# A change to a kernel

A Trainium2 kernel in raw Bass. Each change is traced through the code before it is run; then its result is given, and at the end why.

## The inputs

From the reference program:

~~~python
D_MODEL = 2048
BATCH = 1
SEQ = 256
DEPTH = 1
GRID_W = 64
CTX_LEN = 256
Q_BLOCK = 128
HEAD_DIM = 128
BRANCH_W = 512
N_BRANCHES = 4
MIX_W = N_BRANCHES * BRANCH_W
A_HEADS = 4
A_KV_HEADS = 2
B_HEADS = 4
NA_KH = 8
NA_KW = 16
C_HEADS = 4
C_KV_HEADS = 2
WINDOW = 128
D_HEADS = 4
MLA_KV_RANK = 512
MLA_NOPE = 128
MLA_ROPE = 64
MLA_V = 128
MLA_QK = MLA_NOPE + MLA_ROPE
ROPE_THETA = 10000.0
EPS = 1e-6
IN_SPLITS = (
    A_HEADS * HEAD_DIM, A_KV_HEADS * HEAD_DIM, A_KV_HEADS * HEAD_DIM, BRANCH_W,
    B_HEADS * HEAD_DIM, B_HEADS * HEAD_DIM, B_HEADS * HEAD_DIM, BRANCH_W,
    C_HEADS * HEAD_DIM, C_KV_HEADS * HEAD_DIM, C_KV_HEADS * HEAD_DIM, BRANCH_W,
    D_HEADS * MLA_QK, MLA_KV_RANK, MLA_ROPE, BRANCH_W,
)
IN_COLS = sum(IN_SPLITS)
PLE_DIM = 256
SSM_HEAD_DIM = 64
SSM_INNER = D_MODEL
SSM_HEADS = SSM_INNER // SSM_HEAD_DIM
SSM_GROUPS = 4
SSM_STATE = 128
SSM_CONV = 4
SSM_CHUNK = 128
SSM_HPG = SSM_HEADS // SSM_GROUPS
ATT_HEAD_DIM = 64
FFN_CONV = 3
def setup_inputs(seed=0):
    out = dict(first_inputs(seed))
    for name, value in second_inputs(seed + 1).items():
        if name != "x":
            out[name + "_2"] = value
    return out
def setup_inputs(seed=0):
    import zlib
    import numpy as np
    out = dict(_drawn_inputs(seed))
    spreads = {}
    factors = {'ctx': 3.539,
     'norm_g': 8.0,
     'b_ada': 8.0,
     'a_q_g': 8.0,
     'a_k_g': 8.0,
     'b_q_g': 8.0,
     'b_k_g': 8.0,
     'b_rpb': 8.0,
     'c_q_g': 8.0,
     'c_k_g': 8.0,
     'c_sink': 8.0,
     'd_q_g': 8.0,
     'd_k_g': 8.0,
     'd_kv_g': 8.0,
     'd_w_uk': 6.962,
     'attn_norm_g_2': 3.142,
     'conv_b_2': 28.072,
     'd_skip_2': 200.0,
     'ssm_norm_g_2': 37.776,
     'q_norm_g_2': 67.683,
     'k_norm_g_2': 8.0,
     'sinks_2': 200.0,
     'ffn_norm_g_2': 13.317,
     'ffn_conv_b_2': 13.267,
     'ple_norm_g_2': 200.0,
     'ple_post_g_2': 200.0}
    for name, (base, spread) in spreads.items():
        noise = np.random.default_rng([zlib.crc32(name.encode()), seed]).standard_normal(out[name].shape)
        drawn = base * np.exp(spread * noise) if base else spread * noise
        out[name] = __import__('jax').numpy.asarray(drawn.astype(out[name].dtype))
    for name, factor in factors.items():
        out[name] = (out[name] * factor).astype(out[name].dtype)
    return out
~~~

## The kernel

This version passes the check below. Parts that the changes do not touch are left out, as marked.

~~~python
from contextlib import ExitStack
import numpy as np
import concourse.bass as bass
from concourse import mybir
F32 = mybir.dt.float32
FR = mybir.dt.float32r
I32 = mybir.dt.int32
ALU = mybir.AluOpType
ACT = mybir.ActivationFunctionType
AX = mybir.AxisListType.X
P = 128
D = 2048
# ... lines 13 to 62 left out
class Chain:
    def __init__(self, eng, sem):
        self.eng, self.sem, self.n, self.extra = eng, sem, 0, None
    def __call__(self, ins):
        ins.then_inc(self.sem, 1)
        self.n += 1
        self.eng.wait_ge(self.sem, self.n if self.extra is None else self.extra + self.n)
# ... lines 70 to 77 left out
def build(nc, a, out):
    ctx = ExitStack()
    with ctx:
# ... lines 81 to 94 left out
        ST = at("st", 52576, [P, 632])
# ... lines 96 to 115 left out
        PT = at("probs_t", 15360, [P, 2, 512])
        BM = at("bias_mask", 33792, [P, NT, 4, 4, 64])
        O1 = at("o1", 16384, [P, NT, D])
# ... lines 119 to 177 left out
        bank = [ctx.enter_context(nc.psum_tensor(f"bank{i}", [P, 512], F32)) for i in range(8)]
# ... lines 179 to 199 left out
        tile_used = sem("tile_used")
# ... lines 201 to 208 left out
        xn_ready = sem("xn_ready")
# ... lines 210 to 215 left out
        pv_done = sem("pv_done")
        o_done = sem("o_done")
# ... lines 218 to 246 left out
        g_ready, e_ready, ff_ready, ff_hi, ff_lo = (sem("ffn_g"), sem("ffn_exp"), sem("ffn_product"),
                                                    sem("ffn_hi"), sem("ffn_lo"))
        z_done = sem("z_done")
        qk_ready = sem("qk_ready")
        kdup_ready = sem("k_dup_ready")
        y_scaled = sem("y_scaled")
        s_bb = sem("mod_cols_ready")
        s_tabh = sem("tables_heads")
        dt_rows, dt_t = sem("dt_rows"), sem("dt_transposed")
        s_dq, s_dqr, kd_ready = sem("d_query_squares"), sem("d_query_rstd"), sem("d_keys_ready")
        s_uv = sem("values_low_tokens")
        s_mr = sem("swa_mask")
        s_p, s_pg, s_out = sem("p_loaded"), sem("ple_gain"), sem("out_stored")
        s_ps, s_pr = sem("pe_stored"), sem("pe_reloaded")
        block = ctx.enter_context(nc.Block())
        N_IN1, J_IN1 = 0, 8
        N_KV, J_KV = N_IN1 + 15 * 8, J_IN1 + 15
        N_O1, J_O1 = N_KV + 4, J_KV + 2
        N_IN2, J_IN2 = N_O1 + 32, J_O1 + 4
        N_O2, J_O2 = N_IN2 + 16 * 8 + 1, J_IN2 + 17
        N_PP, J_PP = N_O2 + 64, J_O2 + 4
        N_UP, J_UP = N_PP + 4, J_PP + 4
        N_DN, J_DN = N_UP + 22 * 8, J_UP + 22
        N_PG, J_PG = N_DN + 4 * 22, J_DN + 4
        N_END = N_PG + 32
        R_X, R_KV, R_O1, R_IN2, R_O2, R_PP, R_UP, R_PG = 0, 16, 20, 28, 36, 52, 53, 61
        TILES, LAST = [], {}
        def banks_of(j):
            return bank[0:4] if j % 2 == 0 else bank[4:8]
        SEG_BY_ACT = (5, 8, 11, 14)
        def score_bank(u):
            return bank[u % 2] if u < 32 else bank[(0, 1, 6, 7)[u % 4]]
        def pt_copies(u, by_dve):
            dve = sum(v <= u for v in PT_BY_DVE)
            return dve if by_dve else u + 1 - dve
        def kv_banks(j):
            return banks_of(j + 1)
        N_ADA = 64
        MOD_COLS = {16 * i + 15: i for i in range(3)}
        X_ROUND = {16 * (k // 4) + 16 + k % 4: k for k in range(12)}
        X_TURN = {14: (0,), 15: (1,), 17: (2,), 18: (3,), 31: (4, 5), 32: (6, 7), 47: (8, 9), 48: (10, 11)}
        IN1_LOAD = {16 * (k // 2) + (8, 10)[k % 2]: k for k in range(6)}
        IN1_SPLIT = {16 * (k // 2) + 13 + k % 2: k for k in range(6)}
        IN1_TILE = {16 * (k // 2) + (23, 31)[k % 2]: k for k in range(6)}
        IN1_ORDER = [(jj, g) for jj in range(15) for g in range(8)]
        def ada_tile(n):
            part, i, g = n // 8 % 2, n // 16, n % 8
            return a["w_ada"][256 * g:256 * g + 256, part * D + i * W:part * D + (i + 1) * W]
        GATE_AT = {n: (g,) for g, n in enumerate([10, 12, 14, 16] + list(range(32, 48)) + [56, 58, 60, 62]
                                                 + list(range(64, 72)))}
        PP_BANKS = ((0, 1), (2, 3), (0, 1), (7, 4))
# ... lines 298 to 304 stand in the diff
            if phase == "in1":
                return [[(a["w_in"], 256 * g, 2, c, w) for g in range(8)] for c, w, _, _ in JOBS1]
            if phase == "kv":
                return [[(a[x], 256 * g, 2, 0, 512) for g in range(2)] for x in ("d_w_uk", "d_w_uv")]
            if phase == "o1":
                return [[(a["w_out"], 256 * g, 2, c, 512) for g in range(8)] for c in range(0, D, 512)]
            if phase == "in2":
                return [[(a["w_in_2"], 0, 16, c, w)] if w == 32 else
                        [(a["w_in_2"], 256 * g, 2, c, w) for g in range(8)] for c, w, _ in JOBS2]
            if phase == "o2":
                return [[(a["w_out_2"], 256 * g, 2, c, 512) for g in range(16)] for c in range(0, D, 512)]
            if phase == "dn":
                return [[(a["w_down_2"], 256 * g, 2, c, 512) for g in range(22)] for c in range(0, D, 512)]
            if phase == "pp":
                return [[(a["w_ple_proj_2"], 0, 2, c, 512)] for c in range(0, D, 512)]
            if phase == "pg":
                return [[(a["w_ple_gate_2"], 256 * g, 2, c, 512) for g in range(8)] for c in range(0, D, 512)]
        def floats(tile):
            return tile[2] * tile[4]
        IN1_T, KV_T, O1_T, IN2_T, O2_T, DN_T, PP_T, PG_T = (tiles_of(x) for x in
                                                            ("in1", "kv", "o1", "in2", "o2", "dn", "pp", "pg"))
        for n, (jj, g) in enumerate(IN1_ORDER):
            TILES.append(floats(IN1_T[jj][g]))
            if g == 7:
                LAST[n] = J_IN1 + jj
        for first, jobs in ((N_KV, KV_T), (N_O1, O1_T),
                            (N_IN2, IN2_T), (N_O2, O2_T), (N_PP, PP_T), (N_UP, [[(0, 0, 2, 0, W)] * 8] * 22),
# ... lines 332 to 347 left out
        OCOL = {"A": 0, "B": 512, "C": 1024, "D": 1536}
# ... lines 349 to 351 left out
        MX, NM, SM, RS, ES = (ST[:, o:o + 16].rearrange("p (r n) -> p r n", r=4) for o in (240, 256, 272, 288, 304))
# ... lines 353 to 358 left out
        def value1(m, h, blk):
            j = h * KVH[m] // 4
            if m == "D":
                return vd((blk + 2) % 4)[:, j * P:(j + 1) * P]
            if blk < 2:
                return PC[:, blk, PCC[m] + KVH[m] * P + j * P:PCC[m] + KVH[m] * P + (j + 1) * P]
            c = COL[m] + 512 + KVH[m] * P + j * P
            return PX[:, blk - 2, c:c + P]
        def key_rows(m, j, blk, lo, n):
            if m == "D":
                return kd((blk + 2) % 4)[:, j, lo:lo + n]
            if blk < 2:
                return PC[:, blk, PCC[m] + j * P + lo:PCC[m] + j * P + lo + n]
            c = COL[m] + 512 + j * P + lo
            return PX[:, blk - 2, c:c + n]
# ... lines 374 to 378 left out
        def key_cols(m, j):
            return O1[:, j, OCOL["D"]:OCOL["D"] + 512] if m == "C" else KTD[:, j, :] if m == "D" else KT[:, j, :]
# ... lines 381 to 383 left out
        def key_group(m, j, lo, n, dst):
            return [key_rows(m, j, blk, lo, n) for blk in range(4)], dst
# ... lines 386 to 423 left out
        def row_rounds(src, gain, base):
            return [([src[:, t, (2 * r + i) * P:(2 * r + i + 1) * P] for i in range(2) for t in range(NT)],
                     [(256 * i, 256 * i + 256, COLS[:, gain + 2 * r + i:gain + 2 * r + i + 1], None) for i in range(2)]
                     if gain is not None else [(0, 512, None, None)], base + 512 * r)
                    for r in range(src.shape[2] // 256)]
        ROUNDS = {
# ... lines 430 to 432 left out
            R_KV: [([PX[:, t, CKV + k * P:CKV + (k + 1) * P] for t in range(NT)]
                    + [PC[:, t, 2048 + k * P:2048 + (k + 1) * P] for t in range(NT)],
                    [(0, 512, COLS[:, 104 + k:105 + k], None)], 512 * k) for k in range(4)],
            R_O1: row_rounds(O1, None, 0),
            R_IN2: row_rounds(H, 16, 4096),
            R_O2: row_rounds(Y, 64, 0) + row_rounds(Q2, None, 4096),
            R_UP: norm_rounds(32),
            R_PG: row_rounds(H, 48, 0),
            R_PP: row_rounds(PIN, None, 0),
# ... lines 442 to 500 left out
        def _(g):
# ... lines 502 to 507 left out
            def roots(col, n, size, ready=None):
                if ready is None:
# ... lines 510 to 540 left out
            g.wait_ge(xl_ready, R_KV)
# ... lines 542 to 575 left out
            g.wait_ge(o_done, 32)
# ... lines 577 to 611 left out
        def _(act):
# ... lines 613 to 623 left out
            def phase(first, end, copy_out, later=None, moving=None, begin=None):
                for n in range(begin or first + 2, end + 2):
                    if moving is not None and n - 2 - first < len(ROUNDS[moving]):
                        one_round(moving, n - 2 - first)
# ... lines 628 to 634 left out
            def rounds(first):
                for k in range(len(ROUNDS[first])):
                    one_round(first, k)
            def one_round(first, k):
                r, (_, pieces, place) = first + k, ROUNDS[first][k]
                act.wait_ge(tr, r + 1)
                if pieces[0][3] is not None and r % 2 == 1:
                    if r >= 2:
                        act.wait_ge(xl_ready, r - 1)
                    for c0, c1, scale, shift in pieces:
                        ins = nc.scalar.activation(TMP[:, 1, c0:c1], round_bank(r)[:, c0:c1], ACT.Identity, scale=scale,
                                                   bias=shift)
                    own(ins)
                    copy(XH[:, place:place + 512], TMP[:, 1, :]).then_inc(xh_ready, 1)
                    return
                for c0, c1, scale, shift in pieces:
                    dst, src = (PXH if first == R_PP else XH)[:, place + c0:place + c1], round_bank(r)[:, c0:c1]
                    if scale is None:
                        ins = copy(dst, src)
                    elif shift is None:
                        ins = nc.scalar.activation(dst, src, ACT.Copy, scale=scale)
                    else:
                        ins = nc.scalar.activation(dst, src, ACT.Identity, scale=scale, bias=shift)
                ins.then_inc(xh_ready, 1)
# ... lines 659 to 763 left out
            def attend1(first, end, begun=False):
                if not begun:
                    prob1(first)
                for u in range(first, end):
                    if u + 1 < end:
                        prob1(u + 1)
                    copy_pt(u, PT)
                    if 2 <= u <= 5:
                        one_round(R_KV, u - 2)
# ... lines 773 to 778 left out
            def out_kv(j):
                if j == J_KV:
                    act.wait_ge(o_done, 8)
# ... lines 782 to 801 left out
            def later_o1(j, back):
                job_squares(J_O1, JUNK)(j, back)
                if back in (5, 7):
                    one_round(R_IN2, 2 * (j - J_O1) + back // 7)
            phase(N_O1, N_IN2, gate_rows, later_o1, R_O1)
# ... lines 807 to 870 left out
            one_round(R_IN2, 6)
            one_round(R_IN2, 7)
# ... lines 873 to 951 left out
            def later_o2(j, back):
                job_squares(J_O2, JUNK)(j, back)
                if j == J_O2 and back == 5:
                    one_round(R_PP, 0)
# ... lines 956 to 961 left out
            phase(N_O2, N_PP, lambda j: None, later_o2, R_O2)
# ... lines 963 to 1021 left out
            one_round(R_PG, 7)
            act.wait_ge(s_pr, 16)
            for t in range(NT):
                split(N_PG + 5 + t)
                ins = nc.scalar.activation(JUNK[:, :], PE_[:, t, :], ACT.Square, accum_out=ST[:, 34 + t:35 + t])
                if t == 0:
                    own(ins)
            ins.then_inc(sums, 1)
            act.wait_ge(rstd, 15)
            own(nc.scalar.activation(ST[:, 42:44], ST[:, 40:42], ACT.Copy, scale=0.5))
            def out_pg(j):
                if j > J_PG:
                    act.wait_ge(evac, j)
                for t in range(NT):
                    ins = nc.scalar.activation(SG[:, t, :], banks_of(j)[t][:, :], ACT.Tanh, scale=ST[:, 42 + t:43 + t])
                ins.then_inc(se_exp, 1)
            phase(N_PG, N_END, out_pg, begin=N_PG + 7)
        @block.vector
        def _(dve):
            own = Chain(dve, v_own)
            tt_, ts_, stt = nc.vector.tensor_tensor, nc.vector.tensor_scalar, nc.vector.scalar_tensor_tensor
            def lo(n, slot, size):
                dve.wait_ge(hi_ready, n + 1)
                tt_(wlo[:, slot, 0:size], raw[:, slot, 0:size], whi[:, slot, 0:size].bitcast(F32),
                    ALU.subtract).then_inc(lo_ready, 1)
            def split(n):
                if n < N_END:
# ... lines 1049 to 1055 stand in the diff
                        gate_tile(gate_no)
                    if n == N_IN1 + 77:
                        gate_columns()
                    if copy_out and n - 2 in LAST:
                        dve.wait_ge(tile_used, n - 1)
                        copy_out(LAST[n - 2])
                    for back in range(3, 14):
                        if later and n - back in LAST and n - back >= first:
                            later(LAST[n - back], back)
            def rounds(first):
                for k in range(len(ROUNDS[first])):
                    one_round(first, k)
            def one_round(first, k):
                r, (_, pieces, place) = first + k, ROUNDS[first][k]
                dve.wait_ge(xh_ready, r + 1)
                if pieces[0][3] is not None and r % 2 == 0:
                    if r >= 2:
                        dve.wait_ge(xl_ready, r - 1)
                    for c0, c1, scale, shift in pieces:
                        ins = ts_(TMP[:, r % 2, c0:c1], round_bank(r)[:, c0:c1], scale, shift, ALU.mult, ALU.add)
                    own(ins)
                if pieces[0][3] is not None:
                    tt_(XL[:, place:place + 512], TMP[:, r % 2, :], XH[:, place:place + 512].bitcast(F32),
                        ALU.subtract).then_inc(xl_ready, 1)
                    return
                xh, xl = (PXH, PXL) if first == R_PP else (XH, XL)
                for c0, c1, scale, _ in pieces:
                    lo_, hi_ = xl[:, place + c0:place + c1], xh[:, place + c0:place + c1].bitcast(F32)
                    src = round_bank(r)[:, c0:c1]
                    if scale is None:
                        ins = tt_(lo_, src, hi_, ALU.subtract)
                    else:
                        ins = stt(lo_, src, scale, hi_, ALU.mult, ALU.subtract)
                ins.then_inc(xl_ready, 1)
            def silu_from_tanh(t, x):
                own(stt(t, t, 1.0, x, ALU.add, ALU.mult))
# ... lines 1092 to 1103 left out
            def scale_heads(src, col, gains):
                h = 0
                for n, gain in gains:
                    for k in range(h, h + n):
                        ins = stt(src[:, k, :], src[:, k, :], ST[:, col + k:col + k + 1], gain, ALU.mult, ALU.mult)
# ... lines 1109 to 1135 left out
            ins.then_inc(xn_ready, 1)
# ... lines 1137 to 1142 left out
            def mod_columns(i):
# ... lines 1144 to 1150 left out
                own(stt(sb, sb, 1.0, pair(COLS[:, 4 * i:4 * i + 4]), ALU.add, ALU.mult))
# ... lines 1152 to 1167 left out
            def gate_tile(g):
                c, k = g // 8, 2 * (g % 8)
                dve.wait_ge(gw_in[g % 2], 16 * (g // 2 + 1))
                for i in range(2):
# ... lines 1172 to 1174 left out
                    else:
                        ins = stt(GACC[c][:, :], w, s, GACC[c][:, :], ALU.mult, ALU.add)
# ... lines 1177 to 1209 left out
            def negmax(u, nh, width, scale, masked, nsink):
                dve.wait_ge(sc_done, u + 1)
                if masked is not None:
                    cols, mask = masked
                    own(tt_(cols, cols, mask, ALU.add))
                own(nc.vector.tensor_reduce(MX[:, u % 4, 0:nh],
                                            score_bank(u)[:, :].rearrange("p (h k) -> p h k", h=nh), AX, ALU.max))
                if nsink is None:
                    ts_(NM[:, u % 4, 0:nh], MX[:, u % 4, 0:nh], -scale, None, ALU.mult).then_inc(nm_ready, 1)
                    return
                own(stt(NM[:, u % 4, 0:nh], MX[:, u % 4, 0:nh], -scale, nsink, ALU.mult, ALU.min))
                tt_(MX[:, u % 4, 0:nh], NM[:, u % 4, 0:nh], nsink, ALU.subtract).then_inc(nm_ready, 1)
            def denominator(u, nh, sink):
                dve.wait_ge(ex_done, u + 1)
                if sink:
                    own(tt_(SM[:, u % 4, 0:nh], SM[:, u % 4, 0:nh], ES[:, u % 4, 0:nh], ALU.add))
                own(nc.vector.reciprocal(RS[:, u % 4, 0:nh], SM[:, u % 4, 0:nh]))
                dve.wait_ge(pv_done, u + 1)
            def scores1(u):
                m, h, t = UNITS1[u]
                s = bank[u % 2]
                masked = None
                if m == "B":
                    masked = (s[:, 256:512], BM[:, t, h, :, :].rearrange("p r c -> p (r c)"))
                if m == "C":
                    c = 256 + P * (1 - t)
                    masked = (s[:, c:c + P], CM[:, t * P:(t + 1) * P])
                negmax(u, 1, 512, S192 if m == "D" else S128, masked, SNK1[:, 4 + h:5 + h] if m == "C" else None)
            def output1(u):
                m, h, t = UNITS1[u]
                denominator(u, 1, m == "C")
                stt(O1[:, t, OCOL[m] + h * P:OCOL[m] + (h + 1) * P], bank[4 + u % 2][:, 0:P], RS[:, u % 4, 0:1],
                    PX[:, t, GCOL[m] + h * P:GCOL[m] + (h + 1) * P], ALU.mult, ALU.mult).then_inc(o_done, 1)
            def key_scale(h, tts):
                for tt in tts:
                    k = kd(tt)[:, h, :]
                    col = SSQ["D"] + 8 + 4 * tt + h
                    ins = stt(k, k, ST[:, col:col + 1], gains["D"][1], ALU.mult, ALU.mult)
                own(ins)
            def key_rope(pair, t):
                rope(kd(t)[:, 2 * pair:2 * pair + 2, P:192], RTABD[:, 64 * t:32 + 64 * t],
                     RTABD[:, 32 + 64 * t:64 + 64 * t], RT)
            def attend1(first, end, begun=False):
                if not begun:
                    scores1(first)
                    scores1(first + 1)
                for u in range(first, end):
                    if u + 2 < end:
                        scores1(u + 2)
                    if u > first:
                        output1(u - 1)
                    if 2 <= u <= 5:
                        one_round(R_KV, u - 2)
                    if u == 7:
                        gate("D", 5)
                    if u == 9:
                        dve.wait_ge(rstd, 6)
                    if 9 <= u <= 12:
                        key_scale((u - 9) // 2, (0, 1) if u % 2 else (2, 3))
                    if 17 <= u <= 20:
                        key_scale(2 + (u - 17) // 2, (0, 1) if u % 2 else (2, 3))
                    if u in (13, 21):
                        key_rope(u // 16, 0)
# ... lines 1273 to 1278 stand in the diff
                jj = j - J_IN1
                if jj in QKV_JOBS:
                    m = QKV_JOBS[jj]
                    if back == 3:
                        if m == "A":
                            dve.wait_ge(s_tabh, 7 * 16)
                        dve.wait_ge(evac, j + 1)
                    if back in (3, 4):
                        head_squares(m, back - 3)
                    if back == 5:
                        head_squares(m, 2)
                        head_squares(m, 3)
                        dve.sem_inc(sums, 1)
                    if back == 8:
                        dve.wait_ge(rstd, 2 + MIX.index(m))
                    if back in (8, 10):
                        head_scale(m, (back - 8) // 2)
                    if back in (9, 11) and m != "B":
                        head_rope(m, (back - 9) // 2)
                    if back == 12:
                        head_scale(m, 2)
                        head_scale(m, 3)
                        dve.sem_inc(hd_ready, 1)
                if jj == 11:
                    if back == 3:
                        dve.wait_ge(evac, j + 1)
# ... lines 1305 to 1319 left out
                if jj == 13:
# ... lines 1321 to 1326 left out
                    if back == 9:
# ... lines 1328 to 1330 left out
                        ins.then_inc(xn_ready, 1)
            phase(N_IN1, N_KV, None, later_in1, begin=9)
            attend1(0, 8)
            dve.wait_ge(o_done, 8)
# ... lines 1335 to 1339 left out
            for t in range(NT):
                v = BM[:, t].rearrange("p h r c -> p (h r) c")
                ins = stt(v, v, 1.0 / S128, over_heads(BMK[:, :], 16), ALU.mult, ALU.add)
# ... lines 1343 to 1373 left out
            def later_o1(j, back):
                if back in (5, 7):
                    one_round(R_IN2, 2 * (j - J_O1) + back // 7)
            phase(N_O1, N_IN2, out_o1, later_o1, R_O1)
            def normalize(src, col, parts, dst):
                for k in parts:
# ... lines 1380 to 1382 left out
                    ins.then_inc(xn_ready, 1)
            def dt_part(back):
# ... lines 1385 to 1395 left out
                if back == 4:
# ... lines 1397 to 1399 left out
                    for part in (6.28125, 0.0019350051879882812, 3.019915981956753e-07):
                        own(stt(ANG, ANG_K, -part, ANG, ALU.mult, ALU.add))
# ... lines 1402 to 1406 left out
                if back == 7:
                    dve.wait_ge(s_dt_a, 1)
                    own(stt(DT, DT_V, 0.0, DT_L, ALU.max, ALU.add))
                    stt(ADT, DT, -1.0, DT_EA.rearrange("p (a h) -> p a h", a=1).to_broadcast([P, NT, 32]),
# ... lines 1411 to 1440 left out
            def later_in2(j, back):
# ... lines 1442 to 1466 left out
                if back in (6, 7, 8):
# ... lines 1468 to 1470 left out
                    for i in range(4):
# ... lines 1472 to 1474 left out
                        ins = stt(y[:, tap:256], x[:, 0:256 - tap], wt, y[:, tap:256], ALU.mult, ALU.add)
# ... lines 1476 to 1479 left out
                if back == 11:
                    dve.wait_ge(cve_ready, q + 1)
                    own(stt(xbc(4 * q, 4), CVE[:, q % 2], 1.0, CV[:, q % 2], ALU.add, ALU.mult))
# ... lines 1483 to 1487 left out
            one_round(R_IN2, 6)
            one_round(R_IN2, 7)
# ... lines 1490 to 1563 left out
            def output2(u):
# ... lines 1565 to 1567 left out
                tt_(q3[t][:, heads[0]:heads[-1] + 1:2, :], heads3(bank[4 + u % 2][:, 0:64 * nh], nh),
                    b32(RS[:, u % 4, 0:nh]), ALU.mult).then_inc(o_done, 1)
# ... lines 1570 to 1587 left out
            one_round(R_O2, 0)
# ... lines 1589 to 1597 left out
            def later_o2(j, back):
                if j == J_O2 and back == 5:
                    one_round(R_PP, 0)
            dve.wait_ge(s_h, 32)
            phase(N_O2, N_PP, add_h(J_O2), later_o2, R_O2)
# ... lines 1603 to 1619 left out
            def conv3(acc, chunk, part):
                def tap(k, i):
# ... lines 1622 to 1625 left out
                    return stt(y[:, k:256], x[:, 0:256 - k], wt, y[:, k:256], ALU.mult, ALU.add)
# ... lines 1627 to 1635 left out
            def after_up(pair, part):
# ... lines 1637 to 1640 left out
                if part == 4:
                    dve.wait_ge(e_ready, pair + 1)
                    own(stt(EG[:, :, :], EG[:, :, :], 1.0, AG[:, :, :], ALU.add, ALU.mult))
                if part == 5:
                    stt(EG[:, :, :], EG[:, :, :], 0.5, AU[:, :, :], ALU.mult, ALU.mult).then_inc(ff_ready, 1)
# ... lines 1646 to 1694 left out
            def out_pg(j):
# ... lines 1696 to 1699 left out
                for t in range(NT):
                    e = PE_[:, t, c:c + W]
                    ins = stt(e, e, ST[:, 34 + t:35 + t], PG[:, c:c + W], ALU.mult, ALU.mult)
                own(ins)
                dve.wait_ge(se_exp, 10 + j - J_PG)
                own(stt(SG[:, :, :], SG[:, :, :], 1.0, PE_[:, :, c:c + W], ALU.add, ALU.mult))
                stt(H[:, :, c:c + W], SG[:, :, :], 0.5, H[:, :, c:c + W], ALU.mult, ALU.add).then_inc(evac, 1)
            phase(N_PG, N_END, out_pg, begin=N_PG + 5)
        @block.tensor
        def _(pe):
            mm = nc.tensor.matmul
# ... lines 1711 to 1713 left out
            def token_major(b4, nt, t, k0, last, stride, base, width, slot, xh=XH, xl=XL, c0=0):
                for c in range(c0, t):
                    k = k0 + c
                    wh = whi[:, slot, c * width:(c + 1) * width]
                    wl = wlo[:, slot, c * width:(c + 1) * width]
                    for tt in range(nt):
                        o = base + k * stride + tt * P
                        for i, (x, w) in enumerate(((xl, wh), (xh, wh), (xh, wl))):
                            ins = mm(b4[tt][:, 0:width], x[:, o:o + P], w, start=k == 0 and i == 0,
                                     stop=k == last and i == 2)
                return ins
            def feature_major(b4, t, k0, last, slot, base=0):
                for c in range(t):
                    k = k0 + c
                    for f in range(4):
                        o = c * W + f * P
                        mm(b4[f][:, :].rearrange("p (s n) -> p s n", s=2), whi[:, slot, o:o + P],
                           XHL[:, :, base + k * 256:base + (k + 1) * 256], start=k == 0, stop=False)
                        ins = mm(b4[f][:, 256:512], wlo[:, slot, o:o + P],
                                 XH[:, base + k * 256:base + (k + 1) * 256], start=False, stop=k == last)
                return ins
            def narrow(b, slot, base):
                for k in range(KD):
                    for i, (w, x) in enumerate(((whi, XL), (whi, XH), (wlo, XH))):
                        ins = mm(b[0:32, 0:256], w[:, slot, 32 * k:32 * k + 32],
                                 x[:, base + k * 256:base + (k + 1) * 256],
                                 start=k == 0 and i == 0, stop=k == KD - 1 and i == 2)
# ... lines 1741 to 1748 stand in the diff
                        one_round(first, r, normalized)
                if k < len(ROUNDS[first]):
                    pe.wait_ge(xl_ready, first + k + 1)
            PG_ROUND = {N_DN + 22 * (k // 2 + 1) + 3 + 2 * (k % 2): k for k in range(6)}
            IN2_ROUND = {N_O1 + 8 * (k // 2 + 1) + 3 + 2 * (k % 2): k for k in range(6)}
            def jobs(first, j0, tiles, stride, base=0, kinds=None, nts=None, moving=None, normalized=None):
                n = first
                for jj, job in enumerate(tiles):
                    j = j0 + jj
                    if j >= 2:
                        pe.wait_ge(evac, j - 1)
                    last = sum(t[2] for t in job) - 1
                    k0 = 0
                    for t in job:
                        if moving is not None:
                            met_rounds(moving, n - first, normalized)
                        if n == N_IN2 + 3:
                            pe.wait_ge(evac, J_IN2)
                            one_round(R_IN2, 6)
                            one_round(R_IN2, 7)
                        if N_IN2 <= n < N_IN2 + 8:
                            pe.wait_ge(xl_ready, R_IN2 + n - N_IN2 + 1)
                        if n == N_PG + 3:
                            pe.wait_ge(evac, J_PG)
                            one_round(R_PG, 6)
                            one_round(R_PG, 7)
                        if N_PG <= n < N_PG + 8:
                            pe.wait_ge(xl_ready, R_PG + n - N_PG + 1)
                        if n in IN2_ROUND:
# ... lines 1778 to 1780 left out
                            one_round(R_IN2, IN2_ROUND[n])
# ... lines 1782 to 1796 left out
                        if n == 8 * 9 + 2:
                            pe.wait_ge(s_ones, 1)
                            pe.wait_ge(gw_used, 32)
                            for k in range(KD):
                                ins = mm(bank[7][:, 2 * k:2 * k + 2], GACC[k // 4][:, (k % 4) * P:(k % 4 + 1) * P], ONES,
                                         start=True, stop=True)
                            ins.then_inc(s_gc, 1)
                        if n == N_O1 + 8:
                            for k in range(KD):
                                ins = mm(bank[(2, 3, 6, 7)[k // 4]][:, (k % 4) * P:(k % 4 + 1) * P],
# ... lines 1807 to 1812 left out
                        if n == N_O2 + 17:
                            pe.wait_ge(s_p, 16)
                            one_round(R_PP, 0)
                        if n == N_IN2 + 8:
                            pe.wait_ge(rstd, 7)
                            for tt in range(NT):
                                ins = mm(bank[2][:, tt * P:(tt + 1) * P], ST[:, 40 + tt:41 + tt].to_broadcast([P, P]),
# ... lines 1820 to 1827 left out
            def rounds(first, normalized=None):
                for k in range(len(ROUNDS[first])):
                    one_round(first, k, normalized)
            def one_round(first, k, normalized=None):
                r, sources = first + k, ROUNDS[first][k][0]
                if 2 <= r < R_O1:
                    pe.wait_ge(xl_ready, r - 1)
                elif r >= 4:
                    pe.wait_ge(xl_ready, r - 3)
                if normalized is not None and (r - first) % 2 == 0:
                    pe.wait_ge(xn_ready, normalized + (r - first) // 2 + 1)
                for i, src in enumerate(sources):
                    ins = nc.tensor.transpose(round_bank(r)[:, i * P:(i + 1) * P], src, ID[:, :])
                ins.then_inc(tr, 1)
# ... lines 1842 to 1859 left out
                    ins = nc.tensor.transpose(bank[2 + u % 2][:, i * P:(i + 1) * P],
                                              buf[:, u % 2, i * P:(i + 1) * P], ID[:, :])
                ins.then_inc(pt_done, 1)
            pe.wait_ge(s_start, 32)
            pe.wait_ge(s_silc, 1)
            nc.tensor.transpose(bank[4][:, 0:32], CROW[0:32, :], ID[0:32, 0:32]).then_inc(s_ct, 1)
            pe.wait_ge(s_ctc, 1)
            def mod_columns(i):
                pe.wait_ge(evac, 2 * i + 2)
                for k in range(4 * i, 4 * i + 4):
                    for w in range(2):
                        ins = mm(bank[5][:, 256 + 32 * w + 2 * k:258 + 32 * w + 2 * k], MOD[:, (2 * i + 1 - w) % 4,
                                 (k % 4) * P:(k % 4 + 1) * P], SEL[:, 0:2], start=True, stop=True)
                ins.then_inc(s_modc, 1)
            def in1_tile(n):
                jj, g = IN1_ORDER[n]
                pe.wait_ge(xl_ready, R_X + 2 * g + 2)
                tile(n, n % RING, lambda: token_major(banks_of(J_IN1 + jj), JOBS1[jj][2], 2, 2 * g, KD - 1, 512, 0, 512,
                                                      n % RING))
            for n in range(N_ADA):
                j, slot = n // 8, n % ADA_RING
                if n % 8 == 0 and j >= 1:
                    pe.wait_ge(evac, j)
                pe.wait_ge(ada_in[slot], 16 * (n // ADA_RING + 1))
                for c in range(2):
                    k = 2 * (n % 8) + c
                    q = 32 * (k % 4)
# ... lines 1887 to 1893 stand in the diff
                if n == 15:
                    pe.wait_ge(s_cols, 1)
                for k in X_TURN.get(n, ()):
                    if k == 0:
                        pe.wait_ge(xn_ready, 1)
                    one_round(R_X, k)
                if n in MOD_COLS:
                    mod_columns(MOD_COLS[n])
                if n == N_ADA - 1:
                    one_round(R_X, 12)
                    one_round(R_X, 13)
                    mod_columns(3)
                if n in IN1_TILE:
                    in1_tile(IN1_TILE[n])
            one_round(R_X, 14)
            one_round(R_X, 15)
            in1_tile(6)
            in1_tile(7)
            pe.wait_ge(evac, J_IN1)
            pe.wait_ge(s_bb, 4)
            for n in range(8, 16):
                in1_tile(n)
            jobs(16, J_IN1 + 2, IN1_T[2:], 512, 0, nts=[j[2] for j in JOBS1[2:]])
            def scores1(u):
                m, h, t = UNITS1[u]
                if u >= 2:
                    pe.wait_ge(ex_done, u - 1)
                if u in GROUPS_BY:
                    pe.wait_ge(ht_copied, GROUPS_BY[u])
                j = h * KVH[m] // 4
                ins = mm(bank[u % 2][:, :], QTS[m][:, h, t * P:(t + 1) * P], key_cols(m, j), start=True,
                         stop=m != "D")
                if m == "D":
                    ins = mm(bank[u % 2][:, :], QTRD[0:64, h, t * P:(t + 1) * P], KTR[0:64, j, :], start=False,
                             stop=True)
                ins.then_inc(sc_done, 1)
            def values1(u):
                m, h, t = UNITS1[u]
                pe.wait_ge(pt_copied, u + 1)
                if u >= 2:
                    pe.wait_ge(o_done, u - 1)
                for blk in range(4):
                    ins = mm(bank[4 + u % 2][:, 0:P], PT[:, u % 2, blk * P:(blk + 1) * P], value1(m, h, blk),
                             start=blk == 0, stop=blk == 3)
                ins.then_inc(pv_done, 1)
            def attend1(first, end, begun=False):
# ... lines 1940 to 1945 stand in the diff
                        scores1(u + 2)
                    if u == 9:
                        pe.wait_ge(s_uv, 1)
# ... lines 1949 to 1958 stand in the diff
                        if k == 14:
                            pe.wait_ge(hd_ready, 4)
                        if k in (16, 22):
                            pe.wait_ge(kd_ready, k // 11)
                        groups(k, GROUPS1[k:k + 1])
                values1(end - 1)
            pe.wait_ge(hd_ready, 1)
            groups(0, GROUPS1[0:4])
            attend1(0, 8)
            pe.wait_ge(xl_ready, R_O1)
            for n in range(N_KV, N_O1):
                j, g = J_KV + (n - N_KV) // 2, (n - N_KV) % 2
                if n == N_KV + 2:
                    pe.wait_ge(o_done, 8)
                if n == N_KV + 3:
                    pe.wait_ge(hd_ready, 2)
                    pe.wait_ge(evac, J_KV + 1)
                    groups(4, GROUPS1[4:10], 2)
                if n < N_KV + 3:
                    tile(n, n % RING, lambda: token_major(kv_banks(j), 4, 2, 2 * g, 3, 512, 0, 512, n % RING))
                    continue
                pe.wait_ge(lo_ready, n + 1)
                token_major(kv_banks(j), 4, 1, 2 * g, 3, 512, 0, 512, n % RING)
                scores1(8)
# ... lines 1983 to 1989 stand in the diff
                by_act = sum(a <= b for a in SEG_BY_ACT)
                if b in SEG_BY_ACT:
                    pe.wait_ge(seg_in_a, by_act)
                else:
                    pe.wait_ge(seg_in, b + 1 - by_act)
                if b >= 4:
                    pe.wait_ge(seg_e, b - 3)
                mm(bank[b % 4][:, :], SLT, RR[b % 4][:, :, :].rearrange("p h l -> p (h l)"), start=True,
                   stop=True).then_inc(seg_ps, 1)
            def scores2(u):
                t, heads = UNITS2[u - 32]
                if u >= 36:
                    pe.wait_ge(ex_done, u - 2)
                nh, w = len(heads), 256 if t else P
                for v in (u, u + 1):
                    mm(score_bank(v)[:, :].rearrange("p (h k) -> p h k", h=nh), IDR[:, :],
                       MKR[:, 256 - w:256].rearrange("p (h k) -> p h k", h=1).to_broadcast([P, nh, w]), start=True,
                       stop=False)
                for i in range(nh):
                    for v in (u, u + 1):
                        h = UNITS2[v - 32][1][i]
                        q = 64 * (h % 2)
                        ins = mm(score_bank(v)[:, i * w:(i + 1) * w], QT2[q:q + 64, h // 2, t * P:(t + 1) * P],
                                 KT2[q:q + 64, h // 4, 0:w], start=False, stop=i == nh - 1)
                        if i == nh - 1:
                            ins.then_inc(sc_done, 1)
            def states_step(i):
                if i == 1:
                    pe.wait_ge(s_dt_v, 2)
                    pe.wait_ge(evac, J_IN2 + 12)
                    for t in range(NT):
                        mm(bank[2][:, 32 * t:32 * t + 32], TRI, ADT[:, t, :], start=True, stop=True)
                    mm(bank[2][:, 64:96], ONE, ADT[:, 0, :], start=True, stop=True).then_inc(s_cs, 1)
# ... lines 2023 to 2029 left out
                if i == 13:
                    pe.wait_ge(hd_ready, 5)
                    pe.wait_ge(s_dt_v, 3)
                    for t in range(NT):
                        for g in range(4):
                            ins = mm(bank[3 - t][:, g * P:(g + 1) * P], XBB[:, g, t * P:(t + 1) * P],
                                     XBB[:, 4 + g, t * P:(t + 1) * P], start=True, stop=True)
                        ins.then_inc(cb_ps, 1)
                if i in (21, 24):
                    for k in range(4):
                        if i == 21:
# ... lines 2041 to 2044 left out
                            mm(bank[(2, 3, 6, 7)[k]][:, :], BT[:, k, :], XDEC[:, k * W:(k + 1) * W], start=True,
                               stop=True).then_inc(st_ps, 1)
                        else:
                            if k == 0:
                                pe.wait_ge(st_ready, 4)
                            mm(bank[(2, 3, 6, 7)[k]][:, :], XBB[:, 4 + k, P:2 * P], PREV[:, k * W:(k + 1) * W],
# ... lines 2051 to 2058 left out
            for b in range(16):
# ... lines 2060 to 2063 left out
                for i in range(4):
                    c = 64 * ((h0 + i) % 8)
                    ins = mm(bank[6 + (b // 2) % 2][:, c:c + 64], m_ring(b)[:, i, :],
# ... lines 2067 to 2087 left out
            def values2(u):
                t, heads = UNITS2[u - 32]
                copied(u)
                pe.wait_ge(o_done, u - 1)
                nb = 2 if t else 1
                for i, h in enumerate(heads):
                    for blk in range(nb):
                        c = (i * nb + blk) * P
                        v = 512 + (h // 4) * 64
                        ins = mm(bank[4 + u % 2][:, i * 64:(i + 1) * 64], PT2[:, u % 2, c:c + P],
                                 KV2[:, blk, v:v + 64], start=blk == 0, stop=blk == nb - 1)
# ... lines 2099 to 2101 left out
            for u in range(32, 56):
# ... lines 2103 to 2107 left out
                if u == 55:
                    pe.wait_ge(y_scaled, 8)
                    for k in range(3):
                        one_round(R_O2, k)
            values2(55)
            jobs(N_O2, J_O2, O2_T, 256, moving=R_O2)
# ... lines 2114 to 2123 left out
            pe.wait_ge(xl_ready, R_PP + 1)
# ... lines 2125 to 2173 left out
~~~

## The check

Each version is built for the chip and then run in the instruction-level simulator with its race detector on. The run must end, and the outputs must be finite and agree with the reference within bounds. A version can fail by a data race, a semaphore race, a deadlock, NaN or inf, wrong values, a read of memory that it has not written, or a refusal by the build. The simulator fills memory that was never written with NaN and refuses most reads of bytes that still belong to an earlier tile.

## Change 1, to the kernel above

~~~diff
--- before.py
+++ after.py
@@ -298,7 +298,7 @@
         def round_bank(r):
             if r < R_O1:
                 return bank[6 + r % 2]
-            if R_O2 <= r < R_PP:
+            if R_O1 <= r < R_IN2 or R_O2 <= r < R_PP:
                 return bank[(2, 6, 7, 3)[r % 4]]
             return bank[((4, 5, 6, 7) if R_UP <= r < R_PG else (2, 3, 6, 7))[r % 4]]
         def tiles_of(phase):
@@ -1049,7 +1049,7 @@
                     lo(n, n % RING, TILES[n])
             def phase(first, end, copy_out=None, later=None, moving=None, begin=None):
                 for n in range(begin or first + 2, end + 2):
-                    if moving is not None and (moving == R_O2) <= n - 2 - first < len(ROUNDS[moving]):
+                    if moving is not None and (moving in (R_O1, R_O2)) <= n - 2 - first < len(ROUNDS[moving]):
                         one_round(moving, n - 2 - first)
                     split(n)
                     for gate_no in GATE_AT.get(n - 1, ()):
@@ -1273,6 +1273,8 @@
                     if u in (15, 22):
                         key_rope(u // 16, 1)
                         dve.sem_inc(kd_ready, 1)
+                if end == 32:
+                    one_round(R_O1, 0)
                 output1(end - 1)
             LATENT = [PX[:, tt, CKV:CKV + 512] if tt < 2 else PC[:, tt - 2, 2048:2560] for tt in range(4)]
             def later_in1(j, back):
@@ -1741,8 +1743,10 @@
                 return ins
             def met_rounds(first, k, normalized):
                 for r in ((0, 1, 2) if k == 0 else (k + 2,)):
-                    if first == R_O2 and r < 3:
+                    if first in (R_O1, R_O2) and r < 3:
                         continue
+                    if first == R_O1 and r == 6:
+                        pe.wait_ge(o_done, 32)
                     if first == R_O2 and r == 8:
                         pe.wait_ge(o_done, 56)
                     if r < len(ROUNDS[first]):
@@ -1887,7 +1891,7 @@
                     ins = mm(bank[4][q:q + 32, :], CT32[:, k, :], ADA[slot][:, c * W:(c + 1) * W],
                              start=k < 4, stop=k >= KD - 4)
                 ins.then_inc(ada_used, 1)
-                if n == 8:
+                if n == 4:
                     pe.wait_ge(s_ctx, 10 * 16)
                     nc.tensor.transpose(bank[5][:, 0:124], G1[0:124, :], ID[0:124, 0:124])
                     nc.tensor.transpose(bank[5][:, 128:256], G2[:, :], ID[:, :]).then_inc(s_colp, 1)
@@ -1940,6 +1944,9 @@
                 if not begun:
                     scores1(first)
                     scores1(first + 1)
+                    pe.wait_ge(xn_ready, 2)
+                    one_round(R_KV, 0)
+                    one_round(R_KV, 1)
                 for u in range(first, end):
                     transpose_p(u, PR)
                     if u + 2 < end:
@@ -1949,10 +1956,11 @@
                         pe.wait_ge(evac, J_O1)
                     if u > first:
                         values1(u - 1)
-                    if u == 2:
-                        pe.wait_ge(xn_ready, 2)
-                    if 2 <= u <= 5:
+                    if 4 <= u <= 5:
                         one_round(R_KV, u - 2)
+                    if u == 31:
+                        for k in range(3):
+                            one_round(R_O1, k)
                     for k in GROUPS_AT.get(u, ()):
                         if k == 10:
                             pe.wait_ge(hd_ready, 3)
@@ -1983,7 +1991,6 @@
                 scores1(9)
                 token_major(kv_banks(j), 4, 2, 2 * g, 3, 512, 0, 512, n % RING, c0=1).then_inc(tile_used, 1)
             attend1(8, 32, True)
-            pe.wait_ge(o_done, 32)
             jobs(N_O1, J_O1, O1_T, 256, moving=R_O1)
             TRI, SLT, ONE = KC2[:, 256:384], KC2[:, 384:512], KC2[:, 512:640]
             def seg(b):
~~~

### Trace

1. The hunks, in the diff's order.
- `round_bank`: rounds 20..27 (R_O1) move from banks 2,3,6,7 to 2,6,7,3.
- DVE `phase`: with `moving == R_O1`, round 0 is skipped.
- DVE `attend1`: when `end == 32`, `one_round(R_O1, 0)` runs before `output1(31)`.
- PE `met_rounds`: O1 rounds 0..2 are skipped there, and round 6 waits `o_done` 32.
- PE ADA loop: the G1/G2 transposes into bank 5 move from n 8 to n 4.
- PE `attend1`, not begun: the `xn_ready` 2 wait and R_KV rounds 0,1 move ahead of the loop.
- PE `attend1` body: only u 4,5 still issue R_KV rounds; u 31 issues O1 rounds 0..2.
- PE: `pe.wait_ge(o_done, 32)` before the O1 jobs is removed.

2. Is every round issued exactly once on each engine? On PE, O1 rounds 0,1,2 come at u=31, then `met_rounds` k=1 gives 3 and k=5 gives 7. ACT's phase runs 0..7. DVE runs 0 in `attend1`; `True <= 0` is false, so its phase starts with 1 at n=N_O1+3. In KV, PE issues 0,1 early and 2,3 at u=4,5, while ACT and DVE run 0..3 at u=2..5. The `tr`, `xh_ready` and `xl_ready` counts agree.

3. Are the banks free at u=31? Round 20 writes bank 2, which last held unit 30's transposed probabilities. `values1(30)` comes first and waits `pt_copied` 31, so that copy is finished. Bank 3 holds unit 31's transpose, whose copy may be pending. The new order puts only rounds 23 and 27 there, and they are issued after `values1(31)`, which waits `pt_copied` 32. With the old order round 21 would have hit bank 3, so the `round_bank` hunk is necessary and closes this point.

4. Rounds 21 and 22 use banks 6 and 7. Rounds 18 and 19 were evacuated before the KV jobs by `pe.wait_ge(xl_ready, R_O1)`. Attention head groups appear to use 6 and 7 as well. Their copies gate scores through `pe.wait_ge(ht_copied, GROUPS_BY[u])`, and `scores1(31)` was issued at u=29. The last D groups are needed by then.

5. Reuse inside O1: round 23 waits `xl_ready` 20. Round 24 waits 21, which releases round 20's bank 2. Round 25 waits 22 for bank 6, round 26 waits 23 for bank 7, and round 27 waits 24 for bank 3. The four-step period is kept. The jobs use banks 4,5 (J_O1=25, odd) and then 0,1, so they do not meet the rounds. The gate matmuls into 2,3,6,7 at N_O1+8 follow the k=7 wait for `xl_ready` 28. R_IN2 in the old order starts after that too.

6. Is O1 written before it is transposed? Rounds 0..2 read columns 0..767, which are A and half of B. `values1(30)` waits `o_done` 29, so units 0..28 are finished. The group waits put the modules in the order A (`hd_ready` 1), B (2), C (3), D (4), with D in the last eight units. Rounds 3..5 cover the rest of B and C. Rounds 6,7 read D's columns from 1536, and `if first == R_O1 and r == 6` waits `o_done` 32. This replaces the removed wait exactly where it is needed.

7. Does the DVE round before `output1(31)` deadlock? It waits `xh_ready` 21. ACT produces that at the head of its O1 phase, after `tr` 21 from PE at u=31. PE's `values1(30)` needs `o_done` 29, incremented earlier in DVE's loop, and `values1(31)` needs 30. Nothing printed on ACT before that phase waits `o_done` 32. ACT lines 782 to 801 are left out, so that much is only as printed. PE's round 6 then finds `output1(31)` ahead of DVE's phase.

8. XH[0:512] and XL[0:512] are now written before unit 31 ends. The KV matmuls, `scores1(31)` and `transpose_p(31)` precede the round on PE, and PE's matmuls complete in program order, as the Trainium skill's TensorE page states. `values1(31)` reads PT and vd. PT is at 15360; the placement of XH, XL and vd is left out.

9. R_KV rounds 0,1 write banks 6 and 7 right after `scores1(1)`. Their `xl_ready` waits are 15 and 16. `xn_ready` 2 comes from DVE's `later_in1`, which precedes its `attend1`, so it does not depend on this PE work. `groups(0, GROUPS1[0:4])` has just run, probably through banks 6 and 7, since the explicit 2 in `groups(4, ..., 2)` looks like an alternative base. Are its last two copies finished? Before, rounds 0,1 followed `scores1(4)`, issued at u=2. Now the guard is `ht_copied` of `GROUPS_BY[0]` or `[1]`. If that value is 4 the banks are free; if it is 2 or 3, round 17 at least races with a copy. The `GROUPS_BY` and `groups` lines are left out, so this stays the largest open risk.

10. Does the early issue stall later work? PE's round 2 at u=4 waits `xl_ready` 17, given by DVE at u=2. DVE there needs `sc_done` 5, issued by PE at u=2. No cycle follows.

11. The n=4 transposes still wait `s_ctx` 160. Bank 5 has no earlier printed use, and `mod_columns` comes at n=15. Whether those loads sit behind ADA slots on their queue is in lines left out; the printed code shows no such dependence.

12. No printed line establishes a fault. The O1 half is coherent: bank rotation, skip conditions and the moved `o_done` wait fit together. The riskiest new access is round 17 into bank 7 after the first groups, guarded by the `ht_copied` wait in `scores1(0)`, whose value is not printed. If it fails, a PSUM race there would come first. The forecast is a pass, with real doubt.

Verdict before the run: it passes the check (chance of passing: 60 in 100).

### Result

The version failed with a data race.

~~~text
PsumBankConflict: PSUM bank conflict (core 0): DVE READ(bank5) and the earlier PE WRITE(bank5) both use PSUM bank 5, partitions 0-31, and nothing orders them: the earlier instruction is PE instruction #2795 and engine DVE is only synchronized with PE instructions through #2783.
Prior Instruction I-11127 :  PE Matmult out=[dt.float32@bank5_set:[[512, 128], [1, 512]]] in=[dt.float32r@wlo_51_set+512:[[4096, 128], [1, 512]], dt.float32r@xhl_52_set+384:[[30720, 128], [1, 128]]] start_tensor_calc=False stop_tensor_calc=False tile_size=(128, 128) tile_position=(0, 0)  update:S[tile_used]++1
Current Instruction I-5606 : DVE TensorScalarPtr wait:S[pv_done]>=32 out=[dt.float32@o1_91_set+3968:[[4096, 128], [1, 128]]] in=[dt.float32@bank5_set:[[512, 128], [1, 128]], dt.float32@st_57_set+300:[[632, 128], [1, 1]], dt.float32@px_83_set+13824:[[13952, 128], [1, 128]]] op0=AluOpType.mult reverse0=False op1=AluOpType.mult reverse1=False apply_transpose=False is_tensor_scalar_addr=False is_scalar_tensor_tensor=True is_tensor_tensor_scan=False negate_second_output=False  update:S[o_done]++1
~~~

## Trying a fix

The DVE read, waiting `pv_done` 32, is `output1(31)`: unit 31 uses `bank[4 + u % 2]`, bank 5, and offset 3968 is 2048 + 1536 + 384. PE #2795 increments `tile_used` and reads XHL from 384: it ends the first O1 tile. `J_O1` is 25, so `banks_of` gives banks 4..7, and `tt` 1 writes bank 5. #2783 ends `values1(31)`; the tile's 2 x 2 x 3 = 12 matmuls are #2784..#2795. Before the tile PE waits `xl_ready` 21, but DVE's round 0 now precedes `output1(31)`, so that orders only `output1(30)`. Deleting `pe.wait_ge(o_done, 32)` set this off; the wait at round 6 comes five tiles late. Step 6 weighed only O1's columns. The wait must precede the first tile; restoring it there also covers bank 4 and keeps the early rounds.

~~~diff
--- before.py
+++ after.py
@@ -1992,4 +1992,5 @@
                 token_major(kv_banks(j), 4, 2, 2 * g, 3, 512, 0, 512, n % RING, c0=1).then_inc(tile_used, 1)
             attend1(8, 32, True)
+            pe.wait_ge(o_done, 32)
             jobs(N_O1, J_O1, O1_T, 256, moving=R_O1)
             TRI, SLT, ONE = KC2[:, 256:384], KC2[:, 384:512], KC2[:, 512:640]
~~~

PE cannot write bank 5 for the O1 job until `output1(31)` has read it. No cycle follows: rounds 0..2 and `values1(31)` are issued before the wait, so ACT and DVE can finish round 0 and reach `output1(31)`. The wait at round 6 becomes redundant but harmless, and no count changes. The remaining risk is a later fault hidden by this one, in the rotated banks 2, 6, 7, 3 or in left-out lines. A pass is likely. Chance of passing: 86 in 100.

The patched version passed the check.

The run confirms that ordering the first O1 tile after `output1(31)` closes the race; it was not on a chip. The patch cures the fault and keeps the early rounds, giving up an overlap of unit 31's output with the first tiles. DVE's `one_round(R_O1, 0)` after `output1(31)` is another place, untested. "five tiles late" is false: round 6 comes at k = 4, after four tiles.

## Why change 1 failed

Before one engine writes a PSUM bank and quadrant for a new use, the write must be ordered, by its own wait or through other waits, after another engine's last read of the old use there. By the Trainium skill's PSUM page, hardware does not arbitrate between two engines on one bank and quadrant. A start matmul also overwrites the result, so a chip is exposed (not run).

Before the change, the wait in front of the O1 jobs supplied that order for both output banks; the `evac` wait of 24 in `jobs` says nothing of the last unit. The `xl_ready` 21 wait before the first tile supplied it too, because DVE's round 0 then came after `output1(31)`. The change took away both: it deleted the one wait and moved round 0 ahead of the read, so the deletion did not act alone.

The trace in hindsight. Step 5 is true on the banks but stopped short, and step 6 went wrong. Step 5 computed "The jobs use banks 4,5 (J_O1=25, odd)" but compared them only with the transpose rounds, not with the banks in `values1` and `output1`. Step 6 then said that the moved wait "replaces the removed wait exactly where it is needed", considering only the transposes' reads of O1.

Setting 4 + 31 % 2 = 5 beside banks 4 and 5, and noting that `one_round(R_O1, 0)` precedes `output1(31)` on DVE, would have shown it.

Step 12's claims that no printed line establishes a fault and that the O1 half is coherent are therefore false. Step 12 also named step 9's worry about bank 7 the riskiest access and expected a race there first; the run reported bank 5. The patched version keeps that early round, so the check found no race there. The counts in steps 2, 3 and 10 hold.

To carry over. When a semaphore wait is moved later, list every buffer and PSUM bank that it guarded, and check the work now issued ahead of it against each pending read or write, not only the one that the new place serves. Check also whether the same change weakens another wait that gave the same order.
